# A change to a kernel

A Trainium2 kernel in raw Bass. Each change is traced through the code before it is run; then its result is given, and at the end why.

## The inputs

From the reference program:

~~~python
D_MODEL = 1024
BATCH = 1
SEQ = 512
DEPTH = 2
D_MIX = D_MODEL
D_SGU = D_MIX // 2
SGU_GROUPS = 4
SGU_GROUP_DIM = D_SGU // SGU_GROUPS
CHUNK = 128
D_ATTN = D_MIX - D_SGU
N_HEADS = 4
HEAD_DIM = D_ATTN // N_HEADS // 2
V_HEAD_DIM = 2 * HEAD_DIM
ROT_DIM = HEAD_DIM // 4
ROPE_THETA = 500000.0
Q_BLOCK = 128
D_FF = 2816
CONV_WIDTH = 3
EPS = 1e-6
D_IN = 2 * D_SGU + 3 * D_ATTN
_first_inputs = first_inputs
_narrow_inputs = first_inputs
DEPTH_2 = 1
D_RNN = D_MODEL // 2
RNN_BLOCKS = 8
RNN_BLOCK = D_RNN // RNN_BLOCKS
CONV_WIDTH_2 = 4
LRU_C = 8.0
N_HEADS_2 = 8
HEAD_DIM_2 = 64
N_KV = 2
REP = N_HEADS_2 // N_KV
D_ATT = N_HEADS_2 * HEAD_DIM_2
CMP_LEN = 32
CMP_STRIDE = 16
CMP_HIDDEN = 256
SLC_BLOCK = 64
SLC_TOPK = 16
WINDOW = 512
Q_BLOCK_2 = 64
D_FF_2 = 4 * D_MODEL
NEG = -1e30
FORCED = 1e4
_drawn_inputs = setup_inputs
def setup_inputs(seed=0):
    out = dict(first_inputs(seed))
    for name, value in second_inputs(seed + 1).items():
        if name != "x":
            out[name + "_2"] = value
    return out
def setup_inputs(seed=0):
    import zlib
    import numpy as np
    out = dict(_drawn_inputs(seed))
    spreads = {}
    factors = {'ada_b_2': 4.934,
     'conv_b_2': 7.848,
     'lru_ba_2': 64.0,
     'lru_bx_2': 24.291,
     'cmp_pos_k_2': 8.0,
     'cmp_pos_v_2': 3.628,
     'norm_rnn_out_2': 4.921,
     'norm_att_out_2': 4.714,
     'post_norm_mix_2': 3.405,
     'pre_norm_mlp_2': 3.27,
     'post_norm_mlp_2': 3.619}
    for name, (base, spread) in spreads.items():
        noise = np.random.default_rng([zlib.crc32(name.encode()), seed]).standard_normal(out[name].shape)
        drawn = base * np.exp(spread * noise) if base else spread * noise
        out[name] = __import__('jax').numpy.asarray(drawn.astype(out[name].dtype))
    for name, factor in factors.items():
        out[name] = (out[name] * factor).astype(out[name].dtype)
    return out
~~~

## The kernel

This version passes the check below. Parts that the changes do not touch are left out, as marked.

~~~python
from contextlib import ExitStack
import numpy as np
import concourse.bass as bass
from concourse import mybir
F32 = mybir.dt.float32
F32R = mybir.dt.float32r
I32 = mybir.dt.int32
ALU = mybir.AluOpType
ACT = mybir.ActivationFunctionType
AX = mybir.AxisListType
P = 128
S = 512
NT = S // P
# ... lines 14 to 17 left out
HT = HALF // P
# ... lines 19 to 93 left out
def plan():
# ... lines 95 to 119 left out
    add(("out2r",), "H", 4)
# ... lines 121 to 156 left out
def split_quarter(kind, part, slot, q):
    if kind in ("F", "U", "Q"):
        return part[:, slot, :].rearrange("p (k c) -> p k c", k=DT)
    if kind == "W":
        w = (P, P, 24)[q]
        return part[:, slot, 0:DT * w].rearrange("p (k c) -> p k c", k=DT)
    if kind in ("T", "C"):
        return part[:, slot, :]
    if kind == "H":
        return part[:, slot, :].rearrange("p (k c) -> p k c", k=2)
    if kind == "S":
        return part[:, slot, :].rearrange("p (k c) -> p k c", k=4)
    k = int(kind[1])
    return part[:, slot, 0:k * 256].rearrange("p (k c) -> p k c", k=k)
# ... lines 171 to 197 left out
def beside_units():
# ... lines 199 to 206 left out
    add(("q2", 1), [(0, 3), (1, 2), (2, 2), (3, 1)])
    add(("q2", 2), [(4, 2), (5, 2), (6, 2), (7, 1), (8, 1)])
    add(("q2", 3), [(n, 1) for n in range(9, 15)] + [(18, 2)])
    add(("out2r", 0), [(21, 2), (22, 2)])
    add(("out2r", 1), [(23, 1), (24, 1), (25, 1), (26, 1)])
    add(("out2r", 2), [(27, 2), (28, 2)])
    add(("out2r", 3), [(29, 2), (30, 2)])
    add(("out2r", 4), [(31, 2), (32, 1), (33, 1)])
# ... lines 215 to 221 stand in the diff
def bank_plan(st):
    b = Banks()
    b.ffn = {}
    b.take("cols0", 3)
    for f in range(DT):
        b.take(("x", f), (f + 4) % 8)
    def norm(e, bank=7):
        b.take(("norm", e), 3 if e == ("final",) else bank, counted=False)
# ... lines 230 to 317 left out
    for i in range(2 * NT):
        b.take(("out2r", i), 7, st["out2r",].g0 + 2 * (i // NT) + 1 if i % NT == NT - 1 else None)
    for n in range(NU + 4):
# ... lines 321 to 327 left out
        if 0 <= u < NU and u % 9 == 1:
            b.take(("O2", u // 9), 6, counted=False)
    norm(("att",), 6)
# ... lines 331 to 347 left out
def norm_plan():
# ... lines 349 to 360 left out
    for e, k in ((("final",), DT), (("rnn",), HT), (("att",), HT)):
# ... lines 362 to 368 left out
def split_plan():
# ... lines 370 to 374 left out
    for name, n in (("mix2", DT), ("cmp", 2), ("rnn", HT), ("att", HT), ("mlp", DT), ("act2", 4 * FG2)):
# ... lines 376 to 379 left out
def build(nc, a):
    STR = plan()
    BK = bank_plan(STR)
# ... lines 383 to 386 left out
    with ExitStack() as ctx:
        def sb(name, shape, dt=F32, where=ctx):
            return where.enter_context(nc.sbuf_tensor(name, shape, dt))
        def sem(name):
            return ctx.enter_context(nc.semaphore(name))
# ... lines 392 to 401 left out
        with ExitStack() as part:
            h = sb("h", [P, DT, S], F32, part)
        sb("first_of_h", [P, 6 * S])
        t_h = sb("t_h", [P, 2 * S], F32R)
        with ExitStack() as part:
            n_f32 = sb("n_f32", [P, 2, DT, S], F32, part)
        n_hi = sb("n_hi", [P, DT, S], F32R)
        n_lo = sb("n_lo", [P, DT, S], F32R)
        zb = sb("zb", [P, 4096])
        zc = sb("zc", [P, 2048])
        with ExitStack() as part:
            za = sb("za", [P, 4096], F32, part)
        x_hi = sb("x_hi", [P, 4, S], F32R)
        x_lo = sb("x_lo", [P, 4, S], F32R)
        zy = sb("zy", [P, 4096])
        with ExitStack() as part:
            tb = sb("tb", [P, 3, S], F32, part)
        cb_hi = sb("cb_hi", [P, 16, 64], F32R)
        sb("rest_of_tb", [P, S])
        with ExitStack() as part:
            sq = sb("sq", [P, 2, S], F32, part)
            ss = sb("ss", [P, 2, S], F32, part)
        t_sq = sb("t_sq", [P, 2 * S], F32R)
        t_ss = sb("t_ss", [P, 2 * S], F32R)
        blkw = sb("blkw", [P, 2, HT, P])
        with ExitStack() as part:
            rotF = sb("rotF", [P, 2, S], F32, part)
        cb_lo = sb("cb_lo", [P, 16, 64], F32R)
        with ExitStack() as part:
            zd = sb("zd", [P, 3328], F32, part)
        t_zd = sb("t_zd", [P, 3, 2 * S], F32R)
        sb("rest_of_zd", [P, 256])
        cw2 = [sb(f"cw2_{i}", [P, 2, P]) for i in range(2)]
        ones = sb("ones", [P, P])
        cols = sb("cols", [P, 6, P])
        par = sb("par", [P, DEPTH, FG * 16])
        more = sb("more", [P, 144])
        with ExitStack() as part:
            const = sb("const", [P, NCONST], F32, part)
        sb("first_of_const", [P, P])
        t_const = sb("t_const", [P, 2 * S], F32R)
        sb("rest_of_const", [P, NCONST - P - 2 * S])
        swapped = sb("swapped", [P, 2, S])
        banks = ctx.enter_context(nc.psum_tensor("ps", [P, 8 * S], F32))
        ps = [banks[:, i * S:(i + 1) * S] for i in range(8)]
        full = [sem(f"full{i}") for i in range(8)]
        free = [sem(f"free{i}") for i in range(8)]
        landed = [sem(f"landed{i}") for i in range(2)]
        whi_ready, wlo_ready = sem("whi_ready"), sem("wlo_ready")
        quarter_done = sem("quarter_done")
        ada_in, ada_used = sem("ada_in"), sem("ada_used")
        ident_in, consts_in, pos_in = sem("ident_in"), sem("consts_in"), sem("pos_in")
        x_in = [sem(f"x_in{t}") for t in range(NT)]
        first_in = [sem(f"first_in{q}") for q in range(2)]
# ... lines 456 to 483 left out
        sp_abs, sp_ready = sem("sp_abs"), sem("sp_ready")
        sub_root, sub_rstd = sem("sub_root"), sem("sub_rstd")
        y_zero, y_sent = sem("y_zero"), sem("y_sent")
        y_scaled, out_set = sem("y_scaled"), sem("out_set")
        turn_out = sem("turn_out")
        tile6_done = sem("tile6_done")
        y_squared, y_eps, y_root, y_gained = sem("y_squared"), sem("y_eps"), sem("y_root"), sem("y_gained")
        rows_set, h_squared, h_eps, h_root = sem("rows_set"), sem("h_squared"), sem("h_eps"), sem("h_root")
# ... lines 492 to 498 stand in the diff
        def source(st, q):
            raw_ = raw[st.index % 2]
            if st.kind != "S":
                return raw_quarter(st.kind, raw_, q)
            if SUM_AT[q] is not None:
                return wsum[SUM_AT[q]]
            return weight_block(raw_, *((0, 0), None, (0, 1), None, None, (1, 1), (1, 0))[q])
        def four(buf):
# ... lines 507 to 530 left out
        def freed(key):
            return free[BK[key][0]]
# ... lines 533 to 567 left out
        nmx, lsum, rec = small[:, 0:4], small[:, 4:8], small[:, 8:12]
        vss = small[:, 12:28]
        subsum = more[:, 124:140]
        lamd, lame, lamneg, subg = small[:, 28:32], small[:, 32:36], small[:, 36:38], small[:, 38:40]
        eps, zero1 = small[:, 40:41], small[:, 41:42]
        mxs = small[:, 44:48]
        mod = more[:, 0:ADA_T]
        gs1, gs2, pg1, pg2 = (more[:, 48 + 8 * i:56 + 8 * i] for i in range(4))
        csilu = more[:, 80:88]
        spt = more[:, 88:116]
        cmx, csum = more[:, 116:124], more[:, 124:132]
        gr, xc = tiles(za[:, 0:2048]), tiles(za[:, 2048:4096])
        oT = xc
        cval = [tiles(part[:, :, :].rearrange("p m s -> p (m s)"), 16) for part in (sq, ss)]
        q2 = tiles(zc[:, :])
        kk = [tiles(zb[:, i * 1024:(i + 1) * 1024], 2) for i in range(2)]
        kd = [tiles(zb[:, 2048 + i * 1024:3072 + i * 1024], 2) for i in range(2)]
        v2 = [tiles(zd[:, i * 512:(i + 1) * 512]) for i in range(2)]
        gates = tiles(zd[:, 1024:1120])
        turned_in = {"vsel": zc[:, 1536:2048], "vwin": zc[:, 1024:1536], "gates": zc[0:24, 512:1024]}
        kcmp, vcmp = zd[:, 2432:2494], zd[:, 2496:2624]
        ghid = tiles(zd[:, 2624:2752], 2)
# ... lines 590 to 602 left out
        pg2_row = [blkw[:, half, :, :].rearrange("p t c -> p (t c)") for half in range(2)]
# ... lines 604 to 618 left out
        def _(sp):
# ... lines 620 to 651 left out
            def late_loads():
# ... lines 653 to 675 left out
                for j, name in enumerate(("lru_wa_2", "lru_wx_2")):
                    for e in range(2):
                        sp.dma_start(blkw[64 * e:64 * e + 64, j, :, 64 * e:64 * e + 64],
# ... lines 679 to 695 left out
            for l in range(DEPTH):
# ... lines 697 to 701 left out
                def swap_rows(t, j):
# ... lines 703 to 710 left out
                    for base in (0, 64):
                        for to, at in ((base, base + ROT // 2), (base + ROT // 2, base)):
                            sp.dma_start(swapped[to:to + ROT // 2, n % 2, :], (qT, kT)[j][at:at + ROT // 2, t, :])\
# ... lines 714 to 774 left out
            for name, k0 in (("out2r", 0), ("out2", HT)):
# ... lines 776 to 802 left out
        def _(pool):
# ... lines 804 to 807 left out
            pool.memset(blkw[:, :, :, :], 0.0).then_inc(blk_zero, 1)
            pool.memset(swapped[:, :, :], 0.0).then_inc(swap_zero, 1)
            def lo(g, value, used, pieces=range(LO_PARTS)):
# ... lines 811 to 823 left out
                for i in range(pieces[0], min(pieces[-1] + 1, LO_PARTS if st.kind == "H" else count)):
                    if st.kind == "H":
                        c = (i // 2, slice(i % 2 * 256, i % 2 * 256 + 256))
                        part = [v[:, c[0], c[1]] for v in parts]
                    else:
                        c = slice(i * n // count, (i + 1) * n // count)
                        part = [v[:, c] for v in parts]
                    last = pool.tensor_tensor(part[0], part[1], part[2], ALU.subtract)
# ... lines 832 to 848 left out
            def rope(l, t, j):
# ... lines 850 to 852 left out
                turned = swapped[:, n % 2, :]
# ... lines 854 to 885 left out
        def _(act):
# ... lines 887 to 908 left out
            def square(e, i, src, ready, scale=1.0):
                _, _, _, adds, sums = NRM[e]
                act.wait_ge(*ready)
                if i < sums_of(e):
                    used = sums + max(i - 1, 0)
                    if used >= 1:
                        act.wait_ge(sums_ready, used)
                    dst = ss[:, i % 2, :]
                else:
                    n = adds + i - sums_of(e)
                    if n >= 2:
                        act.wait_ge(sq_used, n - 1)
                    dst = sq[:, n % 2, :]
                act.activation(dst, src, ACT.Square, scale=scale).then_inc(sq_ready, 1)
# ... lines 923 to 927 left out
            def squares(e, src, ready):
                for f in range(NRM[e][2]):
                    square(e, f, src(f), ready(f))
# ... lines 931 to 939 left out
            def split_hi(k, src, dst):
                act.wait_ge(val_ready, k + 1)
                act.activation(dst, src, ACT.Copy).then_inc(hi_ready, 1)
            def split_tiles(name, count, at, shift=None, beside=None):
                for f in range(count):
# ... lines 945 to 947 left out
                    if shift is None:
                        split_hi(k, tb[:, k % 3, :], n_hi[:, at + f, :])
                    else:
                        act.wait_ge(val_ready, k + 1)
                        act.activation(n_hi[:, at + f, :], tb[:, k % 3, :], ACT.Identity, bias=shift(f))\
                            .then_inc(hi_ready, 1)
            def raw_hi(e, f, ready):
                act.wait_ge(*ready)
                act.activation(n_hi[:, f, :], h[:, f, :], ACT.Copy, scale=raw_gain(e, f)).then_inc(rawhi_ready, 1)
# ... lines 957 to 967 left out
            for l in range(DEPTH):
                g0 = STR["vs", l].g0
                if l == 0:
                    ensure(g0 + 1)
                    emptied(act, "cols0")
                    for f in range(DT):
                        if f in (3, 5, 7):
                            ensure(g0 + f // 2 + 1)
                        if f < HT:
                            act.activation(n_hi[:, f, :], filled(act, ("x", f))[:, :], ACT.Copy,
# ... lines 978 to 1017 left out
                def sgu_hi(g):
                    k = SPL["sgu", l] + g
                    split_hi(k, tb[:, k % 3, :], x_hi[:, g, :])
# ... lines 1021 to 1026 left out
                def turned_out(v):
                    i, uv = v % 4, l * 16 + v
                    t_ = filled(act, ("T", l, v))
                    if uv >= 2:
                        act.wait_ge(pv_done, uv - 1)
                    act.activation(pT[v % 2][:, 0:(i + 1) * P], t_[:, 0:(i + 1) * P], ACT.Copy)\
                        .then_inc(freed(("T", l, v)), 1)
                for n in range(ATT_STEPS):
                    if (copied := copy_at(n)) is not None:
                        qk_out(*copied)
                    if (tile := tile_at(n)) is not None:
# ... lines 1038 to 1044 stand in the diff
                        act.wait_ge(max_ready, l * 16 + n + 1)
                        for m in range(2):
                            sc = scores[n % 2][:, m, 0:(i + 1) * P]
                            c = 2 * (n % 2) + m
                            act.activation(sc, sc, ACT.Exp, bias=nmx[:, c:c + 1], accum_out=lsum[:, c:c + 1])\
# ... lines 1050 to 1056 stand in the diff
                        if hd < HEADS:
                            square(("sub", l), hd, headT[:, hd, :], (freed(("O", l, hd)), BK["O", l, hd][1] + 1))
                    if n == 16:
                        emptied(act, ("subsum", l, HEADS - 2))
                        if NRM["sub", l][0] >= 1:
                            act.wait_ge(rstd_ready, NRM["sub", l][0])
                        act.activation(rt[:, 0:NT * (HEADS - 1)], subsum[:, 0:NT * (HEADS - 1)], ACT.Sqrt, bias=eps,
                                       scale=1.0 / P).then_inc(sub_root, 1)
                    if n == 17:
                        for hd in range(HEADS - 1):
                            k = SPL["sub", l] + hd
                            split_hi(k, tb[:, k % 3, :], n_hi[:, HT + hd, :])
# ... lines 1069 to 1073 left out
                split_hi(k, tb[:, k % 3, :], n_hi[:, DT - 1, :])
                for m in range(DT):
# ... lines 1076 to 1083 left out
                    square(("ffn", l), m, h[:, m, :], added)
# ... lines 1085 to 1088 left out
                def up_steps(j, first, run_ahead, last=False):
# ... lines 1090 to 1100 left out
                    if last:
                        run_ahead(4)
                        run_ahead(5)
                        for i in range(2):
                            split_hi(SPL["act", l] + 2 * j + i, rb[2 * i], x_hi[:, 2 + i, :])
# ... lines 1106 to 1112 left out
                    for i in range(2):
                        split_hi(SPL["act", l] + 2 * j + i, rb[2 * i], x_hi[:, i, :])
# ... lines 1115 to 1125 left out
                for m in range(DT):
                    ensure(gq + 8 * (FG - 1) + m // 2 + 1 + LOOK)
                    if l == 0:
                        raw_hi(("attn", 1), m, ffn_h(l, m))
                        square(("attn", 1), m, h[:, m, :], ffn_h(l, m))
# ... lines 1131 to 1238 left out
            def mixed_square(f):
                square(("rnn",), f, gr[:, f, :], (gr_ready, f + 1))
# ... lines 1241 to 1264 left out
            def rnn_part(m):
                act.activation(y_rnn[m], filled(act, ("out2r", m))[:, :], ACT.Copy).then_inc(freed(("out2r", m)), 1)
                ensure(STR["out2r",].g0 + m // 2 + (1 if m % 2 else 0) + LOOK)
# ... lines 1268 to 1280 left out
            for n in range(NU + 4):
# ... lines 1282 to 1293 left out
                        if br == "c":
                            sc = scores2[n % 3][:, 0, 124 * m:124 * m + 124]
                            act.activation(sc, sc, ACT.Exp, scale=slope).then_inc(exp_ready, 1)
                        else:
                            sc = scores2[n % 3][:, m, 0:(i + 1) * P]
                            c = 2 * (n % 2) + m
                            act.activation(sc, sc, ACT.Exp, bias=nmx[:, c:c + 1], scale=slope,
                                           accum_out=lsum[:, c:c + 1]).then_inc(exp_ready, 1)
# ... lines 1302 to 1315 stand in the diff
                act.activation(rows_[:, :, f * P:(f + 1) * P], tiles(filled(act, key)), ACT.Copy).then_inc(freed(key), 1)
            for f in range(HT):
                k = SPL["att",] + f
                split_hi(k, tb[:, k % 3, :], n_hi[:, f, :])
                if f == 1:
                    rnn_part(DT - 1)
                    ensure(STR["out2",].g0 + 4)
                if f < 2:
# ... lines 1324 to 1367 left out
            for f in range(DT):
# ... lines 1369 to 1371 left out
                act.activation(n_hi[:, f, :], b[:, :], ACT.Identity, bias=shift, scale=gain).then_inc(hi_ready, 1)
                act.wait_ge(lo_ready, k - 2)
                act.activation(tb[:, k % 3, :], b[:, :], ACT.Identity, bias=shift, scale=gain).then_inc(val_ready, 1)
# ... lines 1375 to 1378 left out
            def hidden_hi(j, hi_=x_hi):
                for t in range(4):
                    split_hi(SPL["act2",] + 4 * j + t, rb[t], hi_[:, t, :])
# ... lines 1382 to 1388 left out
            def part_hi(n, i, src):
# ... lines 1390 to 1394 left out
            part_hi(1, T1, wsum[2])
            part_hi(2, T3, wsum[0])
            part_hi(3, T2, wsum[1])
            ensure(gq + 8)
            part_hi(4, T4, wsum[0])
# ... lines 1400 to 1404 left out
            for j in range(SEVEN_FROM, FG2):
# ... lines 1406 to 1412 left out
                if j == FG2 - 1:
                    act.wait_ge(quarter_done, g + 7)
                    hidden_hi(j, n_hi)
# ... lines 1416 to 1433 left out
        def _(dve):
# ... lines 1435 to 1439 left out
            def add_square(e, i):
                _, sq0, _, adds, _ = NRM[e]
                k = sums_of(e)
                if i < k:
                    return
                n = adds + i - k
                dve.wait_ge(sq_ready, sq0 + i + 1)
                if i >= 2 * k:
                    dve.wait_ge(sq_used, n + 1 - k)
                c = i % k
                dve.tensor_tensor(ss[:, c, :], ss[:, c, :], sq[:, n % 2, :], ALU.add).then_inc(sq_used, 1)
# ... lines 1451 to 1457 left out
            def split_lo(k, src, hi_, lo_):
                dve.wait_ge(hi_ready, k + 1)
                dve.tensor_tensor(lo_, src, hi_, ALU.subtract).then_inc(lo_ready, 1)
            def raw_lo(e, f):
                dve.wait_ge(rawhi_ready, RAW[e] + f + 1)
                dve.scalar_tensor_tensor(n_lo[:, f, :], h[:, f, :], raw_gain(e, f), n_hi.bitcast(F32)[:, f, :],
# ... lines 1464 to 1467 left out
            def norm_split(e, name, count, src, gain, at, shift=None):
                factors = norm_rstd(e) if e != ("mix2",) else filled(dve, ("rstd", e))[:, :]
                def lo_(f):
                    k = SPL[name] + f
                    hi_ = n_hi.bitcast(F32)[:, at + f, :]
                    if shift is None:
                        split_lo(k, tb[:, k % 3, :], hi_, n_lo[:, at + f, :])
                    else:
                        dve.wait_ge(hi_ready, k + 1)
                        dve.scalar_tensor_tensor(n_lo[:, at + f, :], tb[:, k % 3, :], shift(f), hi_,
                                                 ALU.add, ALU.subtract).then_inc(lo_ready, 1)
                for f in range(count):
                    k = SPL[name] + f
                    t = tb[:, k % 3, :]
# ... lines 1482 to 1492 left out
            def first_lo(f):
                dve.wait_ge(rawhi_ready, f + 1)
                dve.scalar_tensor_tensor(n_lo[:, f, :], ps[BK["x", f][0]][:, :], raw_gain(("attn", 0), f),
                                         n_hi.bitcast(F32)[:, f, :], ALU.mult, ALU.subtract).then_inc(rawlo_ready, 1)
# ... lines 1497 to 1507 left out
            def angles():
# ... lines 1509 to 1518 left out
                posf, ang, turn = zc[:, 512:1024], zc[:, 0:512], tb[:, 0, :]
                link(dve.tensor_copy(posf, zc[:, 0:512].bitcast(I32)))
                link(dve.tensor_scalar(ang, posf, const[:, C_INVF:C_INVF + 1], None, ALU.mult))
                for i in range(2):
# ... lines 1523 to 1526 left out
                    for j, part in enumerate(TWO_PI[1:]):
                        link(dve.scalar_tensor_tensor(r, turn, -part, ang if j == 0 else r, ALU.mult, ALU.add))
# ... lines 1529 to 1575 left out
            def modulation(l, gains):
# ... lines 1577 to 1580 left out
                for dst, name, part in gains:
                    last = dve.scalar_tensor_tensor(dst, mod[:, 8 * part:8 * part + 8], 1.0, col(name, 0, DT),
                                                    ALU.add, ALU.mult)
                link(last)
            for f in range(DT):
                add_square(("attn", 0), f)
            for l in range(DEPTH):
# ... lines 1588 to 1599 left out
                for t in range(NT):
                    emptied(dve, ("vs", l, t))
                    link(dve.tensor_tensor(tb[:, t % 3, :], vg[:, t, :], vg[:, t, :], ALU.mult))
                    dve.tensor_reduce(vss[:, 4 * t:4 * t + 4], tiles(tb[:, t % 3, :]), AX.X, ALU.add)\
# ... lines 1604 to 1623 left out
                def rope(t, j):
# ... lines 1625 to 1628 left out
                    dve.tensor_tensor(turn[n % 2], swapped[:, n % 2, :], sinF, ALU.mult).then_inc(swap_read, 1)
# ... lines 1630 to 1632 left out
                def sgu_gate(g):
                    t = tb[:, (SPL["sgu", l] + g) % 3, :]
# ... lines 1635 to 1643 left out
                def sgu_lo(g):
# ... lines 1645 to 1647 left out
                    split_lo(k, tb[:, k % 3, :], x_hi.bitcast(F32)[:, g, :], x_lo[:, g, :])
# ... lines 1649 to 1651 left out
                def sub_scale(hd):
                    k = SPL["sub", l] + hd
                    dve.wait_ge(lo_ready, k - 2)
                    dve.scalar_tensor_tensor(tb[:, k % 3, :], headT[:, hd, :], subg[:, l:l + 1],
                                             filled(dve, ("rstd", ("sub", l, hd)))[:, :],
                                             ALU.mult, ALU.mult).then_inc(val_ready, 1)
                def sub_lo(hd):
                    k = SPL["sub", l] + hd
                    split_lo(k, tb[:, k % 3, :], n_hi.bitcast(F32)[:, HT + hd, :], n_lo[:, HT + hd, :])
# ... lines 1661 to 1678 left out
                            dve.tensor_tensor_reduce(scores[n % 2][:, m, 0:w], filled(dve, ("S", l, n, m))[:, 0:w],
                                                     causal[:, S - w:S], 1.0, LOWEST, ALU.add, ALU.max,
                                                     mxs[:, c:c + 1]).then_inc(freed(("S", l, n, m)), 1)
# ... lines 1682 to 1734 left out
                for m in range(DT):
# ... lines 1736 to 1740 left out
                    if 0 < m < DT - 1:
                        add_square(("ffn", l), m - 1)
# ... lines 1743 to 1745 left out
                for m in range(DT - 2, DT):
                    add_square(("ffn", l), m)
# ... lines 1748 to 1770 left out
                def down_steps(quarter, after=None, tiles_=range(DT)):
                    for m in tiles_:
# ... lines 1773 to 1778 left out
                        if after == ("attn", 1) and m:
                            dve.wait_ge(*ffn_h(l, m - 1))
                            raw_lo(after, m - 1)
                            add_square(after, m - 1)
                    if after == ("attn", 1):
                        dve.wait_ge(*ffn_h(l, DT - 1))
                        raw_lo(after, DT - 1)
                        add_square(after, DT - 1)
                def hidden_lo(j, slot=0):
                    for i in range(2):
                        split_lo(SPL["act", l] + 2 * j + i, rb[2 * i], x_hi.bitcast(F32)[:, slot + i, :],
                                 x_lo[:, slot + i, :])
# ... lines 1791 to 1861 left out
            def block_lo(j):
                k = slice(0, 2 * NCMP)
                split_lo(SPL["cmp",] + j, cval[j][:, :, k], cb_hi.bitcast(F32)[:, :, k], cb_lo[:, :, k])
# ... lines 1865 to 1881 left out
            for t in range(HT):
                emptied(dve, ("g_rnn", t))
                dve.tensor_tensor(gr[:, t, :], gr[:, t, :], inputs[t], ALU.mult).then_inc(gr_ready, 1)
                add_square(("rnn",), t)
            dve.wait_ge(gate_set, 1)
            for n in range(NU + 4):
# ... lines 1888 to 1936 left out
                    else:
                        g = (8 if br == "s" else 16) + 2 * hp
                        link(dve.reciprocal(rec[:, c:c + 2], lsum[:, c:c + 2]))
                        for m in range(2):
                            sc = scores2[v % 3][:, m, 0:(i + 1) * P]
                            last = dve.tensor_scalar(sc, sc, rec[:, c + m:c + m + 1], gates[:, i, g + m:g + m + 1],
                                                     ALU.mult, ALU.mult)
                        last.then_inc(probs_ready, 1)
# ... lines 1945 to 1951 stand in the diff
                    if f == 3:
                        dve.wait_ge(lo_ready, k - 2)
                    dve.scalar_tensor_tensor(tb[:, k % 3, :], gr[:, f, :], col("norm_rnn_out_2", f), factor,
                                             ALU.mult, ALU.mult).then_inc(val_ready, 1)
                v = n - 3
                if 0 <= v < NU and v % 9 == 8:
                    hp = v // 9
# ... lines 1959 to 1966 stand in the diff
                emptied(dve, ("out2r", half * NT + t))
                dve.tensor_tensor(y_token[t][half], y_rnn[half * NT + t], filled(dve, ("out2", half, t))[:, :], ALU.add)\
                    .then_inc(freed(("out2", half, t)), 1)
            def new_rows(t, halves=(0, 1)):
                if halves[0] == 0:
                    dve.wait_ge(y_root, t + 1)
                    link(dve.reciprocal(rstd[:, t:t + 1], rt[:, t:t + 1]))
                for half in halves:
# ... lines 1975 to 1979 left out
                    part = out_rows[:, t, half * S:half * S + S]
                    dve.scalar_tensor_tensor(part, y_gain[t][half], rstd[:, t:t + 1], part, ALU.mult, ALU.add)\
# ... lines 1982 to 2017 left out
            for f in range(DT):
                k = SPL["mlp",] + f
                dve.wait_ge(val_ready, k + 1)
                split_lo(k, tb[:, k % 3, :], n_hi.bitcast(F32)[:, f, :], n_lo[:, f, :])
# ... lines 2022 to 2038 left out
            def hidden2_lo(j, hi_=x_hi, lo_=x_lo):
                for t in range(4):
                    split_lo(SPL["act2",] + 4 * j + t, rb[t], hi_.bitcast(F32)[:, t, :], lo_[:, t, :])
# ... lines 2042 to 2046 left out
            def whole(out, k_half, n_half):
                part_sum(out, half_of(n_hi.bitcast(F32), k_half, n_half), half_of(n_lo.bitcast(F32), k_half, n_half), ALU.add)
            def part_lo(n, i, src):
# ... lines 2050 to 2067 left out
            def mix_products(j):
                g = STR["ff1", j].g0
                u2 = tb[:, 0, :].rearrange("p (m c) -> p m c", m=2)
# ... lines 2071 to 2086 left out
                dve.tensor_tensor(split_quarter("S", w_lo, (g + 6) % 4, 6), source(st, 6),
                                  split_quarter("S", w_hi.bitcast(F32), (g + 6) % 4, 6), ALU.subtract).then_inc(last_lo, 1)
# ... lines 2089 to 2108 left out
            part_lo(1, T1, tc)
            part_lo(2, T3, ta)
            part_lo(3, T2, tb_)
# ... lines 2112 to 2115 left out
            part_lo(4, T4, ta)
# ... lines 2117 to 2120 left out
            for j in range(SEVEN_FROM, FG2):
                mix_products(j)
                if j == FG2 - 1:
                    second_steps(j - 1, range(2))
                    hidden2_lo(j, n_hi, n_lo)
# ... lines 2126 to 2139 left out
            def last_rows(t, halves=(0, 1)):
# ... lines 2141 to 2143 left out
                for half in halves:
                    dve.wait_ge(y_gained, 2 * NT - 1 + LAST.index((t, half)) + 1)
                    part = out_rows[:, t, half * S:half * S + S]
                    dve.scalar_tensor_tensor(part, y_gain[t][half], rstd[:, t:t + 1], part, ALU.mult, ALU.add)\
# ... lines 2148 to 2166 left out
        def _(pe):
# ... lines 2168 to 2195 left out
            def product(out, l_hi, l_lo, r_hi, r_lo, start, stop):
                pe.matmul(out, l_hi, r_hi, start=start, stop=False)
                pe.matmul(out, l_hi, r_lo, start=False, stop=False)
                return pe.matmul(out, l_lo, r_hi, start=False, stop=stop)
# ... lines 2200 to 2240 left out
            def features(keys, g0, split=None, beside=None):
                first = 0
                if split is not None:
# ... lines 2244 to 2246 left out
                    for k in range(DT):
                        pe.wait_ge(lo_ready, split + k + 1)
                        for t in range(2):
                            wh, wl = parts[t]
                            last = product(outs[t][:, :], wh[:, k * P:(k + 1) * P], wl[:, k * P:(k + 1) * P],
                                           n_hi[:, k, :], n_lo[:, k, :], k == 0, k == DT - 1)
# ... lines 2253 to 2256 left out
                for t in range(first, len(keys)):
                    wh, wl = high(g0 + t)
                    out = bank(keys[t])
                    high_then_low(out[:, :], lambda k: (wh[:, k * P:(k + 1) * P], wl[:, k * P:(k + 1) * P]),
                                  lambda k: (n_hi[:, k, :], n_lo[:, k, :]), range(DT), True, True,
                                  lambda: low(g0 + t)).then_inc(quarter_done, 1)
            def tokens(keys, g0, raw=None, beside=None):
                outs = [ps[BK[key][0]] for key in keys]
                for q in range(4):
                    wh, wl = high(g0 + q)
                    for t in range(NT):
                        if q == 0:
                            bank(keys[t])
                        if t == 0:
                            last = high_then_low(outs[t][:, :],
                                                 lambda k: (wh[:, k % 2 * S:k % 2 * S + S], wl[:, k % 2 * S:k % 2 * S + S]),
                                                 lambda k: (n_hi[:, k, 0:P], n_lo[:, k, 0:P]), (2 * q, 2 * q + 1),
                                                 q == 0, q == 3, lambda: low(g0 + q), columns=False,
                                                 made=lambda k: raw is None or pe.wait_ge(rawlo_ready, RAW[raw] + k + 1))
                        for k in (2 * q, 2 * q + 1) if t else ():
                            c = (k % 2) * S
                            last = product(outs[t][:, :], n_hi[:, k, t * P:(t + 1) * P], n_lo[:, k, t * P:(t + 1) * P],
# ... lines 2279 to 2283 left out
            def narrow(key, g, width):
                wh, wl = high(g)
                out = bank(key)
                high_then_low(out[0:width, :],
                              lambda k: (wh[:, k * width:(k + 1) * width], wl[:, k * width:(k + 1) * width]),
                              lambda k: (n_hi[:, k, :], n_lo[:, k, :]), range(DT), True, True,
# ... lines 2290 to 2335 left out
            for l in range(DEPTH):
# ... lines 2337 to 2353 left out
                def project(t, j, halves=(0, 1)):
# ... lines 2355 to 2358 left out
                    last = high_then_low(out[:, :], lambda k: (wh[:, k * P:(k + 1) * P], wl[:, k * P:(k + 1) * P]),
                                         lambda k: (n_hi[:, k, :], n_lo[:, k, :]),
# ... lines 2361 to 2423 left out
                for n in range(ATT_STEPS):
# ... lines 2425 to 2436 left out
                    if n == OUT_AT[-1]:
                        out_tile("outs", DT - 1, x_hi, x_lo)
# ... lines 2439 to 2444 left out
                    if n == 15:
                        out_tile("outs", 5, x_hi, x_lo, range(0, 2))
                    if n in (15, 16, 17):
                        turn(n - 2)
                    if n == 15:
                        out_tile("outs", 5, x_hi, x_lo, range(2, HT))
                    elif n in OUT_STEPS and n != OUT_AT[-1]:
                        m, k0, k1 = OUT_STEPS[n]
                        out_tile("outs", m, x_hi, x_lo, range(k0, k1))
# ... lines 2454 to 2462 left out
                for k in range(HT):
                    pe.wait_ge(lo_ready, SPL["sub", l] + k + 1)
                    for m in range(4):
                        wh, wl = parts[m // 2]
                        c = k * 256 + m % 2 * P
                        last = product(outs[m][:, :], wh[:, c:c + P], wl[:, c:c + P], n_hi[:, HT + k, :],
                                       n_lo[:, HT + k, :], k == 0, k == HT - 1)
# ... lines 2470 to 2476 left out
                for m in range(4, DT):
                    out_tile("outa", m, n_hi[:, HT:DT, :], n_lo[:, HT:DT, :])
                n0 = BK.ffn[l]
                def up(g, j, split=None, raw=None, beside=None):
# ... lines 2481 to 2486 left out
                    def one(t, k):
                        wh, wl = w_hi[:, (g + t) % 4, :], w_lo[:, (g + t) % 4, :]
                        last = product(ps[t][:, :], wh[:, k * P:(k + 1) * P], wl[:, k * P:(k + 1) * P],
                                       n_hi[:, k, :], n_lo[:, k, :], k == 0, k == DT - 1)
# ... lines 2491 to 2514 left out
                    for t in range(0 if split is None and raw is None else 2, 4):
                        ready(t)
                        wh, wl = w_hi[:, (g + t) % 4, :], w_lo[:, (g + t) % 4, :]
                        high_then_low(ps[t][:, :], lambda k: (wh[:, k * P:(k + 1) * P], wl[:, k * P:(k + 1) * P]),
                                      lambda k: (n_hi[:, k, :], n_lo[:, k, :]), range(DT), True, True,
                                      lambda: low_made(t)).then_inc(quarter_done, 1)
                def down(g, j, turn, kn, split, beside=None, x_h=x_hi, x_l=x_lo, slot=0):
                    pe.wait_ge(lo_ready, split + kn * j + kn)
                    for q in range(4):
                        pe.wait_ge(whi_ready, g + q + 1 + turn)
                        wh, wl = w_hi[:, (g + q) % 4, :], w_lo[:, (g + q) % 4, :]
                        for m in (2 * q, 2 * q + 1):
# ... lines 2527 to 2532 left out
                            for k in range(kn) if m % 2 else ():
                                c = k * 256 + (m % 2) * P
                                last = product(ps[4 + m % 4][:, :], wh[:, c:c + P], wl[:, c:c + P],
# ... lines 2536 to 2574 left out
            def recurrence_gates(t):
# ... lines 2576 to 2578 left out
                for j, key in enumerate((("ra", t), ("rx", t))):
                    out = bank(key)
                    pe.matmul(out[:, :], blkw[:, j, t, :], xc[:, t, :], start=True, stop=True)\
# ... lines 2582 to 2640 left out
            block_products(1, 3, 4)
            features([("g_rnn", 3)], STR["g_rnn",].at[3])
            def query_products(t, first, count):
                wh, wl = high(STR["q2",].g0 + t)
                if first == 0:
                    bank(("q2", t))
                out = ps[BK["q2", t][0]]
                low(STR["q2",].g0 + t)
# ... lines 2649 to 2666 stand in the diff
                        last.then_inc(quarter_done, 2)
                    else:
                        last.then_inc(full[BK[key][0]], 1)
            def to_rows(key, src):
                out = bank(key)
                for t in range(NT):
                    last = pe.transpose(out[:, t * P:(t + 1) * P], src[:, t * P:(t + 1) * P], ident)
                last.then_inc(full[BK[key][0]], 1)
# ... lines 2675 to 2686 left out
            def beside_products(n):
# ... lines 2688 to 2695 left out
                row_products("out2r", ("out2r", t), t // NT, t % NT, first, count)
            for key in (("kvs", 2), ("kw",), ("vsel", "rows"), ("vwin", "rows"), ("cout", 0)):
                emptied(pe, key)
            for n in range(NU + 4):
# ... lines 2700 to 2746 left out
                if 0 <= v < NU and UNITS[v][1] != "c":
                    hp, br, i = UNITS[v]
                    g = hp // 2
                    if v % 9 == 1:
                        bank(("O2", hp))
# ... lines 2752 to 2765 left out
            def rnn_products(i):
                row_products("out2r", ("out2r", i), i // NT, i % NT, 0, HT)
# ... lines 2768 to 2770 left out
            norm_sums(("att",))
            last_rnn = ("out2r", ("out2r", DT - 1), 1, NT - 1)
            row_products(*last_rnn, 0, 1)
            spread(("att",))
# ... lines 2775 to 2778 left out
            for k in range(HT):
                pe.wait_ge(lo_ready, SPL["att",] + k + 1)
# ... lines 2781 to 2809 left out
            def down_rows(g, j, turn):
                pe.wait_ge(lo_ready, SPL["act2",] + 4 * j + 4)
                for half in range(2):
                    for t in range(NT):
                        pe.wait_ge(free[4 + t], n0[4 + t] + 2 * j + half)
                        for q in (2 * half, 2 * half + 1) if t == 0 else ():
                            pe.wait_ge(whi_ready, g + q + 1 + turn)
                            wh, wl = w_hi[:, (g + q) % 4, :], w_lo[:, (g + q) % 4, :]
                            last = high_then_low(ps[4][:, :], lambda k: (wh[:, k % 2 * S:k % 2 * S + S],
                                                                         wl[:, k % 2 * S:k % 2 * S + S]),
                                                 lambda k: (x_hi[:, k, 0:P], x_lo[:, k, 0:P]),
                                                 (2 * q - 4 * half, 2 * q - 4 * half + 1), q == 2 * half, q == 2 * half + 1,
                                                 lambda: pe.wait_ge(wlo_ready, g + q + 1 + turn), columns=False)
                        for k in range(4) if t else ():
# ... lines 2824 to 2826 left out
                            last = product(ps[4 + t][:, :], x_hi[:, k, t * P:(t + 1) * P], x_lo[:, k, t * P:(t + 1) * P],
# ... lines 2828 to 2835 left out
            xs = [(n_hi, n_lo, 0, 0), T2, T3, T1, (n_hi, n_lo, 1, 1), T4, (n_hi, n_lo, 1, 0)]
            def seven_products(j):
# ... lines 2838 to 2840 left out
                for i, x in enumerate(xs):
# ... lines 2842 to 2850 left out
                    for k in range(4):
                        c = k * 256 + P
                        last = product(out[:, 256:512], wh[:, c:c + P], wl[:, c:c + P],
# ... lines 2854 to 2859 left out
            for i, (t, half) in enumerate(LAST):
                b = 4 + i % 4
                pe.wait_ge(free[b], n0[b] + 2 * (FG2 - 1) + i // 4)
                for k in range(4):
                    wh, wl = quarter(STR["ff2", FG2 - 1].g0 + 2 * half + k // 2)
                    c = k % 2 * S
                    last = product(ps[b][:, :], n_hi[:, k, t * P:(t + 1) * P], n_lo[:, k, t * P:(t + 1) * P],
# ... lines 2867 to 2887 left out
~~~

## The check

Each version is built for the chip and then run in the instruction-level simulator with its race detector on. The run must end, and the outputs must be finite and agree with the reference within bounds. A version can fail by a data race, a semaphore race, a deadlock, NaN or inf, wrong values, a read of memory that it has not written, or a refusal by the build. The simulator fills memory that was never written with NaN and refuses most reads of bytes that still belong to an earlier tile.

## Change 1, to the kernel above

~~~diff
--- before.py
+++ after.py
@@ -215,7 +215,7 @@
     add(("out2r", 5), [(34, 1), (35, 1), (36, 1), (37, 1)])
     return beside, ready
 BESIDE, READY = beside_units()
-RNN_AT = (12, 13, 19, 20)
+RNN_AT = (5, 6, 7, 8)
 UNITS = attention_units()
 NU = len(UNITS)
 PV_BEFORE = [sum(1 for x in UNITS[:v] if x[1] != "c") for v in range(NU + 1)]
@@ -492,7 +492,6 @@
         diag_ready = sem("diag_ready")
         row_tile_done = sem("row_tile_done")
         t_value, t_hi, t_split = sem("t_value"), sem("t_hi"), sem("t_split")
-        mix_half_read = sem("mix_half_read")
         w_sums, last_lo = sem("w_sums"), sem("last_lo")
         wsum = [h[:, 2 * i:2 * i + 2, :].rearrange("p a b -> p (a b)").rearrange("p (k c) -> p k c", k=4)
                 for i in range(4)]
@@ -1038,7 +1037,7 @@
                         ensure(gqk + 2 * tile[0] + tile[1] + 1 + LOOK)
                     if n in OUT_STEPS:
                         ensure(STR["outs", l].g0 + OUT_STEPS[n][0] // 2 + 1 + LOOK)
-                    if n == 3:
+                    if n in (3, 11):
                         turned_out(n - 2)
                     if n < 16:
                         i = n % 4
@@ -1050,7 +1049,7 @@
                                 .then_inc(exp_ready, 1)
                     if n == 0:
                         sgu_hi(3)
-                    if 0 <= n - 2 < 16 and n != 3:
+                    if 0 <= n - 2 < 16 and n not in (3, 11):
                         turned_out(n - 2)
                     if n >= 6 and (n - 6) % 4 == 0:
                         hd = (n - 6) // 4
@@ -1302,14 +1301,13 @@
                 if n in RNN_AT:
                     f = RNN_AT.index(n)
                     k = SPL["rnn",] + f
-                    if f == 0:
-                        act.wait_ge(mix_half_read, 1)
-                    split_hi(k, tb[:, k % 3, :], n_hi[:, f, :])
+                    split_hi(k, tb[:, k % 3, :], x_hi[:, f, :])
                 if n == NU + 1:
                     act.activation(more[:, 143:144], zero1, ACT.Sqrt)
-                if n >= 12 and (n - 12) % 9 == 0:
-                    f = (n - 12) // 9
+                if n >= 13 and (n - 13) % 9 == 0:
+                    f = (n - 13) // 9
                     square(("att",), f, oT[:, f, :], (freed(("O2", f)), BK["O2", f][1] + 1))
+            square(("att",), HT - 1, oT[:, HT - 1, :], (freed(("O2", HT - 1)), BK["O2", HT - 1][1] + 1))
             rnn_part(DT - 2)
             root(("att",), HALF)
             def to_rows(rows_, key, f):
@@ -1945,7 +1943,7 @@
                 if n - 1 in RNN_AT:
                     f = RNN_AT.index(n - 1)
                     k = SPL["rnn",] + f
-                    split_lo(k, tb[:, k % 3, :], n_hi.bitcast(F32)[:, f, :], n_lo[:, f, :])
+                    split_lo(k, tb[:, k % 3, :], x_hi.bitcast(F32)[:, f, :], x_lo[:, f, :])
                 if n in RNN_AT:
                     f = RNN_AT.index(n)
                     k = SPL["rnn",] + f
@@ -1959,8 +1957,8 @@
                     dve.wait_ge(pv_done, 32 + PV_BEFORE[v + 1])
                     dve.tensor_copy(oT[:, hp, :], ps[6][:, :]).then_inc(freed(("O2", hp)), 1)
                     emptied(dve, ("O2", hp))
-                if n >= 13 and (n - 13) % 9 == 0:
-                    add_square(("att",), (n - 13) // 9)
+                if n >= 14 and (n - 14) % 9 == 0:
+                    add_square(("att",), (n - 14) // 9)
             add_square(("att",), HT - 1)
             norm_split(("att",), ("att",), HT, lambda f: oT[:, f, :], lambda f: col("norm_att_out_2", f), 0)
             def y_add(t, half):
@@ -2649,18 +2647,17 @@
                 for k in range(first, first + count):
                     last = product(out[:, :], wh[:, k * P:(k + 1) * P], wl[:, k * P:(k + 1) * P],
                                    n_hi[:, k, :], n_lo[:, k, :], k == 0, k == DT - 1)
-                    if t == NT - 1 and k == HT - 1:
-                        last.then_inc(mix_half_read, 1)
                 if first + count == DT:
                     last.then_inc(quarter_done, 1)
             def row_products(name, key, half, t, first, count):
                 if first == 0:
                     bank(key)
                 out = ps[BK[key][0]]
+                part_hi, part_lo = (x_hi, x_lo) if name == "out2r" else (n_hi, n_lo)
                 for k in range(first, first + count):
                     wh, wl = quarter(STR[name,].g0 + 2 * half + k // 2)
                     c = k % 2 * S
-                    last = product(out[:, :], n_hi[:, k, t * P:(t + 1) * P], n_lo[:, k, t * P:(t + 1) * P],
+                    last = product(out[:, :], part_hi[:, k, t * P:(t + 1) * P], part_lo[:, k, t * P:(t + 1) * P],
                                    wh[:, c:c + S], wl[:, c:c + S], k == 0, k == HT - 1)
                 if first + count == HT:
                     if t == NT - 1:
~~~

### Trace

1. Hunks in order.
- `RNN_AT` goes from (12, 13, 19, 20) to (5, 6, 7, 8).
- The semaphore `mix_half_read` is dropped.
- `turned_out(9)` moves ahead of the Exp at n == 11 in the first attention loop (two hunks).
- ACT splits the rnn parts into `x_hi[:, f, :]`, with no `mix_half_read` wait. The att squares move from n = 12, 21, 30, 39 to 13, 22, 31, with the last after the loop.
- DVE writes the rnn low parts into `x_lo[:, f, :]`.
- DVE's `add_square(("att",), ...)` moves to n = 14, 23, 32.
- PE loses the increment of `mix_half_read`, and `row_products` reads `x_hi`/`x_lo` when the name is "out2r".

2. `mix_half_read`. Its increment in `query_products` and its wait in the ACT hunk both go, with the declaration. The wait guarded n_hi[:, 0:4] against the q2 products of t = 3. The rnn parts no longer go to n_hi, so that hazard leaves with it. No printed use remains.

3. `turned_out` at n = 3 and 11. For n == 11 it is called once before the Exp, and the later test has `n not in (3, 11)`. Tile 9 is thus turned once, and the order over v stays 8, 9, 10. Could ACT block on PE? `filled(act, ("T", l, 9))` needs the transpose of tile 9, whose probabilities come from Exp step 9, which lies earlier on ACT. `pv_done` is waited to l * 16 + 8, for products of earlier tiles. No cycle shows; PE's place for `turn(9)` is left out.

4. att squares. NU is 36: the attention units are grouped as `v // 9` and `v % 9 == 8`, and HT = 4 heads-pairs fill oT. The loop runs n = 0..39. ACT squares f = 0, 1, 2 at 13, 22, 31; n = 40 is not reached, and the added line squares f = 3. DVE calls `add_square` for 0, 1, 2 at 14, 23, 32 and for 3 after the loop. Each f occurs once in the calls of both engines, in order. The square waits `freed(("O2", f))`, incremented by the copy into oT at n = 11, 20, 29, 38. These counts agree.

5. Moving RNN_AT to 5..8. DVE at n = 5 forms tb from `gr[:, 0, :]` and `factor`; ACT splits at the same n, and DVE takes the low part at n = 6..9. tb slots k % 3: the fourth value at n = 8 waits `lo_ready` k - 2, which counts the split_lo of f = 0, done on DVE at n = 6. At n = 8 the printed split_lo of f = 2 even precedes it. No self-block. Where `factor` is filled is left out, so whether the norm's sums on PE come early enough cannot be settled here.

6. What bytes are x_hi and x_lo at this time? The allocation reads
 `with ExitStack() as part: za = sb("za", [P, 4096], F32, part)`, then `x_hi = sb("x_hi", [P, 4, S], F32R)` and `x_lo = sb("x_lo", [P, 4, S], F32R)`.
 za's space is given back when the block closes, and the next two allocations are 2048 + 2048 four-byte elements, exactly za's 4096. The neighbours have the same form: h is re-covered by 6*S + 2*S, and n_f32 by n_hi and n_lo. So x_hi occupies za[0:2048] and x_lo occupies za[2048:4096].
 The views are `gr, xc = tiles(za[:, 0:2048]), tiles(za[:, 2048:4096])` and `oT = xc`. Therefore x_hi[:, f, :] is gr[:, f, :], and x_lo[:, f, :] is oT[:, f, :].

7. x_hi over gr. Tile f of gr is read by DVE to make tb, which increments `val_ready`; `split_hi` waits `val_ready` k + 1 and only then writes x_hi[:, f]. Each tile is overwritten after its last printed reader, and ACT's own squares of gr were needed for the norm. This overlay holds.

8. x_lo over oT. Is the low part still wanted when oT is written? DVE writes x_lo[:, 0..3] at n = 6, 7, 8, 9. Its readers are the out2r products: `add(("out2r", 0), [(21, 2), (22, 2)])` and so on up to tile 5 at 34..37, with tiles 6 and 7 later still through `rnn_products` and `row_products(*last_rnn, ...)`. Every one of these reads `part_lo[:, k, ...]` for k = 0..3.
 In between DVE executes `dve.tensor_copy(oT[:, hp, :], ps[6][:, :])` at n = v + 3 with v = 8, 17, 26, 35, that is n = 11, 20, 29, 38.
 First trip: n = 11 replaces x_lo[:, 0, :] by attention output of head pair 0, ten steps before out2r 0 reads it at 21. All later out2r tiles add a product of attention output with the weights' high part in place of the rnn low part. That is finite and far larger than a residual, so the values are wrong.

9. Is that overlap also unordered? Take n = 20: the copy to oT[:, 1] waits `pv_done` for unit 17 and then increments `freed(("O2", 1))`. PE's unit (21, 2) reads x_lo[:, 0] and x_lo[:, 1]. The printed PE wait on that freeing is `bank(("O2", hp))` at v % 9 == 1, first at v = 19, two units past 17, where it takes bank 6 for head pair 2. If PE runs v = n - 3, as the loop bound NU + 4 and DVE's own v suggest, that is n = 22, after the read at 21. `row_products` itself waits only for weights through `quarter` and for its bank.
 Middle trip: n = 29 writes oT[:, 2], while out2r 3 reads k = 2, 3 at n = 30; the matching bank wait is at v = 28, n = 31.
 Last: n = 38 writes oT[:, 3], and no later O2 bank is taken, while tile 6 reads x_lo[:, 3] about the end of the loop. `probs_ready` of a step is incremented earlier in DVE's step than the copy, so a PE wait on it need not cover the copy. The remaining PE waits in 2700-2746 are left out. Unless they happen to cover every such pair, DVE's write and PE's read have no order between them.
 PE and DVE are independent engines that only semaphores order, as the Trainium skill's architecture overview says.

10. ACT's att squares read oT[:, f, :], and `norm_split(("att",)...)` reads oT after the loop. The x_lo writes end at n = 9, before the first oT copy on the same engine, so oT itself arrives intact. The damage is to the rnn low parts only. The last reads of xc by the recurrence precede the norm of gr, on which the split depends.

11. Operands: x_hi and x_lo are F32R SBUF tiles of n_hi's type, with `bitcast(F32)` used as before in other splits. No legality question arises.

12. Weighing. The overlay of x_lo and oT is certain from the printed allocations, and the wrong values follow on every schedule. The same overlap gives PE reads and DVE writes of the same bytes at n = 20/21, 29/30 and 38/end with no printed semaphore between them; the race detector would meet these during the run, before outputs are compared. The forecast is a data race first, with wrong values as the alternative should unseen waits order all of those pairs. A hang from the earlier RNN_AT is possible, though nothing printed shows it.

Verdict before the run: it fails with a data race (chance of passing: 5 in 100).

### Result

The version read memory that it had not written, or went out of bounds.

~~~text
RuntimeError: Attempt to read data for sbuf tensor x_lo (id: 27) accessed memory that's potentially conflicting with
  - za (line 389, 
~~~

## Trying a fix

Step 8 found it: `x_lo` (id 27) is read by out2r where a copy into `oT` left bytes of `za`. Line 389 is the allocation inside `sb`; the message is cut there. `oT` needs bytes that q2 has finished with, so it moves under `n_hi[:, 0:4]`.

~~~diff
--- before.py
+++ after.py
@@ -577,5 +577,5 @@
         cmx, csum = more[:, 116:124], more[:, 124:132]
         gr, xc = tiles(za[:, 0:2048]), tiles(za[:, 2048:4096])
-        oT = xc
+        oT = n_f32[:, 0, 0:HT, :]
         cval = [tiles(part[:, :, :].rearrange("p m s -> p (m s)"), 16) for part in (sq, ss)]
         q2 = tiles(zc[:, :])
~~~

The rnn parts keep `za`, while `oT` takes the bytes that change 1 freed. q2 tile 3 reads k = 0 to 3 at units 9 to 12; the copies follow PV of units 8, 17, 26 and 35, likely PE steps 11, 20, 29 and 38. `split_hi` overwrites `oT[:, f]` only after DVE has read it into `tb`. Left-out users of `oT`, `n_f32` or `za`, or a race hidden by the refusal, remain the risk; a pass is likelier. Chance of passing: 75 in 100.

The patched version passed the check.

The pass bears out that the fault lay in the bytes which `oT` shared with `x_lo`; the patched version was not run on a chip. The patch cures the fault, adds no wait and keeps every hunk of change 1. What it gives up is slack: each copy into `oT` now has to follow the q2 read of the same `n_hi` tile. The PE steps given for the PV products were a guess at left-out lines, so that the q2 reads come before the copies rests on the pass, not on printed code.

## Why change 1 failed

The deciding rule is stated in the check: it "refuses most reads of bytes that still belong to an earlier tile". In the kernel before the change the same overlay stood, but the rnn parts went to `n_hi` and `n_lo`, away from `oT`.

A chip would be harmed: the code of the failing version makes PE multiply attention output in place of the low part (not run).

The trace in hindsight. Steps 6 and 8 found the overlay and the overwrite at n = 11; step 12 went wrong in ranking the failures. It put a possible race first, "the race detector would meet these during the run, before outputs are compared", with wrong values as the alternative. It never set the `za` write followed by an `x_lo` read against the check's printed refusal, though that sentence alone turns step 8 into a failure at the read itself.

The order inside `row_products` also speaks against the race at n = 20/21 as the first failure: `for k in range(first, first + count)` reads k = 0, overwritten at n = 11, before k = 1, overwritten at n = 20.

Step 8's "so the values are wrong" therefore describes a chip; in the simulator the run stops before any comparison. The race of step 9 was neither shown nor excluded by the first result. The patched version does not have it, since `oT` and `x_lo` share no bytes there.

To carry over. When a change moves data into a buffer allocated over a released one, list every later write through the older name's views up to the last read; in this check most reads through the newer name of bytes that such a write has taken are refused as soon as they are made, unless the newer name has written them again.
